# A change to a kernel

A Trainium2 kernel in raw Bass for eight cores. Each change is traced through the code before it is run; then its result is given, and at the end why.

## The inputs

From the reference program:

~~~python
D_MODEL = 1024
BATCH = 8
SEQ = 2048
DEPTH = 2
DEC_BATCH = 128
DEC_SEQ = 1
PAST_LEN = 16384
D_MIX = D_MODEL
D_A = 3 * D_MIX // 8
D_C = 3 * D_MIX // 8
D_B = D_MIX - D_A - D_C
POOL_WINDOWS = (2, 4, 8, 16)
N_POOL_GROUPS = len(POOL_WINDOWS)
POOL_GROUP_DIM = D_B // N_POOL_GROUPS
POOL_STATE = max(POOL_WINDOWS) - 1
CONV_A_WIDTH = 31
CONV_C_WIDTH = 3
D_IN = 2 * D_A + D_B + 3 * D_C
D_FF = 4 * D_MODEL
D_PLE = 256
EPS = 1e-6
def setup_inputs(seed: int = 0) -> dict:
    key = jax.random.key(seed)
    ks = jax.random.split(key, 32)
    f32 = jnp.float32
    nrm = lambda k, shape, s: jax.random.normal(k, shape, f32) * s
    return {
        "x_prompt": nrm(ks[0], (BATCH, SEQ, D_MODEL), 1.0),
        "x_sample": nrm(ks[1], (DEC_BATCH, DEC_SEQ, D_MODEL), 1.0),
        "state_conv_a": nrm(ks[2], (DEPTH, DEC_BATCH, CONV_A_WIDTH - 1, D_A), 1.0),
        "state_pool": nrm(ks[3], (DEPTH, DEC_BATCH, POOL_STATE, D_B), 1.0),
        "state_conv_c": nrm(ks[4], (DEPTH, DEC_BATCH, CONV_C_WIDTH - 1, D_C), 1.0),
        "p_prompt": nrm(ks[5], (DEPTH, BATCH, SEQ, D_PLE), 1.0),
        "p_sample": nrm(ks[6], (DEPTH, DEC_BATCH, DEC_SEQ, D_PLE), 1.0),
        "norm_mix_g": 1.0 + nrm(ks[7], (DEPTH, D_MODEL), 0.05),
        "w_in": nrm(ks[8], (DEPTH, D_MODEL, D_IN), D_MODEL ** -0.5),
        "conv_a_w": nrm(ks[9], (DEPTH, CONV_A_WIDTH, D_A), CONV_A_WIDTH ** -0.5),
        "conv_a_b": nrm(ks[10], (DEPTH, D_A), 0.02),
        "ln_a_g": 1.0 + nrm(ks[11], (DEPTH, D_A), 0.05),
        "ln_a_b": nrm(ks[12], (DEPTH, D_A), 0.02),
        "pool_w": nrm(ks[13], (DEPTH, N_POOL_GROUPS, POOL_GROUP_DIM, POOL_GROUP_DIM), POOL_GROUP_DIM ** -0.5),
        "pool_scale": 1.0 + nrm(ks[14], (DEPTH, D_B), 0.1),
        "conv_c_w": nrm(ks[15], (DEPTH, CONV_C_WIDTH, D_C), CONV_C_WIDTH ** -0.5),
        "w_out": nrm(ks[16], (DEPTH, D_MIX, D_MODEL), D_MIX ** -0.5),
        "norm_mlp_g": 1.0 + nrm(ks[17], (DEPTH, D_MODEL), 0.05),
        "w_up": nrm(ks[18], (DEPTH, D_MODEL, D_FF), D_MODEL ** -0.5),
        "w_down": nrm(ks[19], (DEPTH, D_FF, D_MODEL), D_FF ** -0.5),
        "norm_ple_g": 1.0 + nrm(ks[20], (DEPTH, D_MODEL), 0.05),
        "w_ple_gate": nrm(ks[21], (DEPTH, D_MODEL, D_MODEL), D_MODEL ** -0.5),
        "w_ple_proj": nrm(ks[22], (DEPTH, D_PLE, D_MODEL), D_PLE ** -0.5),
        "final_norm_g": 1.0 + nrm(ks[23], (D_MODEL,), 0.05),
    }
~~~

## The kernel

This version passes the check below. Parts that the changes do not touch are left out, as marked.

~~~python
import numpy as np
from contextlib import ExitStack
import concourse.bass as bass
import concourse.mybir as mybir
from concourse.bass_utils import run_bass_kernel_spmd
F32 = mybir.dt.float32
BF16 = mybir.dt.bfloat16
ALU = mybir.AluOpType
AF = mybir.ActivationFunctionType
AX = mybir.AxisListType
NCORES = 8
D = 1024
# ... lines 13 to 15 left out
SEGW = 1040
# ... lines 17 to 20 left out
DEPTH = 2
# ... lines 22 to 24 left out
NSQ = 3
NQ, NDM = 24, 5
POOLED = ("mlp", "nx",)
UP_HEAD, PLE_HEAD, OUT_HEAD = 4, 3, 3
# ... lines 29 to 31 left out
    def __init__(self, idx, seg, li, s0, ph, ns=0):
        self.idx, self.li, self.s0, self.ph, self.ns = idx, li, s0, ph, ns
        self.lo, self.wp = s0 * 128, ph * 128
        self.w, self.h0 = self.wp + ns, seg * 1024 + s0 * 128
SEG_TILES = [
# ... lines 37 to 39 left out
PASSES = [(l, seg) for l in range(DEPTH) for seg in range(2)]
LAST = len(PASSES) - 1
def phase_order(ph, n, tiles, s_tail=0, r_head=0):
    out = [(ph, m, t) for t in tiles for m in range(r_head)]
    out += [(ph, m, t) for m in range(r_head, n - s_tail) for t in tiles]
    tail = list(range(n - s_tail, n))
    for t in tiles:
        out += [(ph, m, t) for m in (tail[::-1] if t is tiles[-1] else tail)]
    return out
def norm_tiles(n):
    return SEG_TILES[PASSES[n + 1][1]] if n < LAST else SEG_TILES[0]
def pass_steps(n):
    l, seg = PASSES[n]
    tiles = SEG_TILES[seg]
    main = phase_order("out", 8, tiles, r_head=OUT_HEAD)
    main += phase_order("up", 32, tiles, r_head=UP_HEAD)
# ... lines 56 to 74 stand in the diff
        if ph in norm_of and (ph != "ple" or n == LAST):
# ... lines 76 to 95 stand in the diff
    if n < LAST:
        spots = spots[:len(spots) * 5 // 8]
    for k, (c, t) in enumerate(nx):
        after[spots[k * len(spots) // len(nx)]].append(("nm" if n < LAST else "fo", "nx", c, t))
    out = []
# ... lines 101 to 107 stand in the diff
        return [("sq", "nx", c, t) for c in range(8)]
    def rest(t):
        return [("sum", "nx", c, t) for c in range(8)] + [("norm", "nx", 0, t)] + [("nm", "nx", c, t) for c in range(8)]
    out = [s for c in range(8) for s in (("sq", "nx", c, t_a), ("sum", "nx", c, t_a))] + rest(t_a)[8:]
    out += [("u", "", i, t_a) for i in range(2)] + [("a", "", 0, t_a)] + squares(t_b)[:NSQ] + [("a", "", j, t_a) for j in (1, 2)]
    out += [s for c in range(8) for s in ([("sq", "nx", c, t_b)] if c >= NSQ else []) + [("sum", "nx", c, t_b)]] + rest(t_b)[8:]
    return out + [("u", "", i, t_b) for i in range(2)] + [("a", "", j, t_b) for j in range(3)]
def later_steps(n):
    tiles, past = SEG_TILES[PASSES[n][1]], SEG_TILES[PASSES[n - 1][1]]
    out = [("u", "", 0, t) for t in tiles] + TAIL[n - 1] + [("u", "", 1, t) for t in tiles]
    rows = [("np", "ple", c, t) for t in past for c in range(8)]
    steps = [("a", "", j, t) for j in range(3) for t in tiles]
    for i, step in enumerate(steps):
        out += rows[i * len(rows) // len(steps):(i + 1) * len(rows) // len(steps)] + [step]
    return out + [("gate", "", m, t) for m in range(2) for t in past]
STEPS, TAIL = zip(*(pass_steps(n) for n in range(LAST + 1)))
A_STEPS = [later_steps(n) if n else first_steps() for n in range(LAST + 1)]
MIX_ORDER = [5, 6, 7, 3, 4, 0, 1, 2]
class Marks:
# ... lines 127 to 133 left out
    def inc(self, name, *key, by=1):
        self.now[name] = self.now.get(name, 0) + by
        self.made[(name,) + key] = self.now[name]
        return self.sem(name), by
    def dma(self, name, *key):
        return self.inc(name, *key, by=16)
# ... lines 140 to 144 left out
    def wait_ge(self, name, *key):
        v = self.marks.value((name,) + key)
        if self.past.get(name, 0) < v:
            self.eng.wait_ge(self.marks.sem(name), v)
            self.past[name] = v
# ... lines 150 to 159 left out
class Builder:
# ... lines 161 to 165 left out
        return self.nc.dram_tensor(name, list(shape), F32, kind="ExternalInput").ap()
    def dram_out(self, name, shape):
        return self.nc.dram_tensor(name, list(shape), F32, kind="ExternalOutput").ap()
# ... lines 169 to 181 left out
        self.wd = {
            "w_in": di("w_in", [DEPTH, 17, 128, 1024]), "w_out": di("w_out", [DEPTH, 8, 128, 1024]),
            "w_up": di("w_up", [DEPTH, 32, 128, 1024]), "w_down": di("w_down", [DEPTH, 32, 128, 1024]),
            "w_pg": di("w_pg", [DEPTH, 8, 128, 1024]), "w_pp": di("w_pp", [DEPTH, 4, 128, 512]),
        }
        self.sca = di("sca", [DEPTH, NS_TOK, 30, DA]); self.spl = di("spl", [DEPTH, NS_TOK, 15, DB])
        self.scc = di("scc", [DEPTH, NS_TOK, 2, DC])
# ... lines 189 to 192 left out
        self.nas = do("nas", [DEPTH, NS_TOK, 29, DA]); self.nps = do("nps", [DEPTH, NS_TOK, 14, DB])
        self.ncs = do("ncs", [DEPTH, NS_TOK, 1, DC])
        self.nan = do("nan", [DEPTH, 128, 3, NS_TOK]); self.npn = do("npn", [DEPTH, 128, 2, NS_TOK])
        self.ncn = do("ncn", [DEPTH, 128, 3, NS_TOK])
    def alloc(self):
        nc, sb = self.nc, self.sb
        self.M = Marks(nc, self.es, self.counted)
        self.H = sb("H", [128, 8, TP], F32)
        self.N = sb("N", [128, 8, SEGW], BF16)
        self.R = sb("R", [128, 32 * SEGW], BF16)
        self.HID = self.R[:, :].rearrange("p (c t) -> p c t", c=32)
        at = {"R": 0}
        def carve(home, shape, dt, lo=None):
# ... lines 206 to 208 left out
            if lo is None:
                lo = at[home]
# ... lines 211 to 222 left out
        self.SPL = carve("R", [2, NS_TOK, 15], F32, lo=3 * SEGW * 2)
        self.CAWT = carve("R", [3, 31], F32, lo=5 * SEGW * 2 + 5760)
        self.SCA = carve("R", [3, NS_TOK, 30], F32, lo=5 * SEGW * 2)
        self.NP = carve("R", [8, SEGW], BF16)
        sums = at["R"]
        early = 8 * SEGW * 2
        self.UTW = {first: [carve("R", [8, 130], F32, lo=(early if first else sums) + i * 4160) for i in range(4)]
                    for first in (True, False)}
        self.YQ = carve("R", [NQ, 128], F32)
        self.YM = carve("R", [NQ, 128], BF16, lo=at["R"])
        self.YSQ = carve("R", [NQ, 128], BF16)
        self.GQ = carve("R", [NQ, 4 + 128], BF16, lo=at["R"])
        self.V = carve("R", [10, 128], F32)
        self.T = carve("R", [8, 128], F32)
        self.SIG = [carve("R", [512], F32) for _ in range(2)]
        self.STA = carve("R", [3, 48], F32)
# ... lines 239 to 244 stand in the diff
        self.NXS = self.PT[:, :, :].rearrange("p c t -> p (c t)").bitcast(F32)
        self.WT = self.PT[:, :, :].rearrange("p c t -> p (c t)")[:, 0:NQ * NDM * 8 * 2].bitcast(F32)
        self.PRM = sb("PRM", [128, NPARAM], F32)
        self.LNH = sb("LNH", [128, 12], F32)
        self.CST = sb("CST", [128, 4], F32)
        self.MSK = sb("MSK", [128, 16], F32)
# ... lines 251 to 254 left out
        self.PW = sb("PW", [128, DEPTH, 2, 128], BF16)
# ... lines 256 to 272 left out
        self.PB = [self.es.enter_context(nc.psum_tensor("pb%d" % i, [128, 512], F32)) for i in range(8)]
        self.bank_of = {}
        self.worder, self.wdone = [], {}
        self.rings()
    def rings(self):
# ... lines 278 to 285 left out
        sig, sq = ring(self.sig_of, 2), ring(self.sq_of, NSQ)
        for n, (l, seg) in enumerate(PASSES):
            for what, kind, m, t in A_STEPS[n]:
                if what == "a":
                    sig(("glu", n, m, t.idx), ("glu", n, m, t.idx))
                elif what == "gate":
                    sig(("ple", n - 1, m, t.idx), ("h", "ple", n - 1, m, t.idx))
                elif what == "sq":
                    sq((kind, n - 1, m, t.idx), ("sum", kind, n - 1, m, t.idx))
            for what, j, t in self.mix_order(n):
                if what == "c":
                    sig(("cc", n, j, t.idx), ("v", n, j, t.idx))
                elif what == "gate":
                    sig(("ple", n - 1, j, t.idx), ("h", "ple", n - 1, j, t.idx))
            for what, kind, m, t in STEPS[n] + (TAIL[n] if n == LAST else []):
                if what == "sq":
                    added = kind in POOLED and m < 7
                    sq((kind, n, m, t.idx), ("pooled", kind, n, m, t.idx) if added else ("sum", kind, n, m, t.idx))
                elif what == "gate":
                    sig(("ple", n - 1, m, t.idx), ("h", "ple", n - 1, m, t.idx))
                elif what == "ple":
                    sig(("ple", n, m, t.idx), ("h", "ple", n, m, t.idx))
    def mix_order(self, n):
        seg = PASSES[n][1]
        tiles = SEG_TILES[seg]
# ... lines 311 to 317 stand in the diff
    def u_rows(self, n):
        return self.UTW[n == 0][0:2]
    def window_rows(self, n):
        return self.UTW[n == 0][2:4]
    def col(self, at):
        return self.PRM[:, at:at + 1]
    def gain(self, kind, n, c):
        l = PASSES[n][0]
        if kind == "mlp":
            return self.col(P_GMLP + l * 8 + c)
        if kind == "ple":
            return self.col(P_GPLE + l * 8 + c)
        if kind == "fin" or n == LAST:
            return self.col(P_GFIN + c)
        return self.col(P_GMIX + PASSES[n + 1][0] * 8 + c)
    def root(self, kind, n, t):
        if kind == "mlp":
            return self.RS[:, t.lo:t.lo + t.w]
        return self.PB[self.bank_of[("ss", kind, n, t.idx)]][:, 0:t.w]
    def pe_program(self):
        nc, M = self.nc, self.M
        pe = Side(M, nc.tensor)
        holder, rest, slots, open_ = [None] * 8, list(range(8)), {}, {}
        def bank(key, freed_by, keep=False):
            b = rest.pop(0)
            if not keep:
                rest.append(b)
            if holder[b] is not None:
                pe.wait_ge(*holder[b])
            holder[b] = freed_by
            self.bank_of[key] = b
            return self.PB[b]
        def weight(name, n, i):
            key = (name, n, i)
            if key not in slots:
                slots[key] = len(self.worder)
                self.worder.append(key)
                pe.wait_ge("w%d" % (slots[key] % NSLOT), slots[key])
            return slots[key]
        def project(key, freed_by, i, rhs, cols, order=range(8), k0=0):
            pb = bank(key, freed_by)
            order = list(order)
            for at, k in enumerate(order):
                ins = nc.tensor.matmul(pb[:, 0:cols], self.WS[i % NSLOT][:, k0 + k, :], rhs(k),
                                       start=(at == 0), stop=(at == len(order) - 1))
            ins.then_inc(*M.inc("mm", *key))
            self.wdone[i] = key
        def side_by_side(groups, rhs, cols, ks, part):
            for key, freed_by, i in groups if part != "last" else []:
                open_[key] = bank(key, freed_by)
            for at, k in enumerate(ks):
                moving = rhs(k)
                for key, freed_by, i in groups:
# ... lines 371 to 373 left out
                    if end:
                        ins.then_inc(*M.inc("mm", *key))
                        self.wdone[i] = key
        def sums(kind, n, c, t):
            at = self.sum_count.get((kind, n, t.idx), 0)
# ... lines 379 to 387 left out
            pb = self.PB[self.bank_of[("ss", kind, n, t.idx)]]
# ... lines 389 to 391 left out
            else:
                pe.wait_ge("sq", kind, n, c, t.idx)
            nc.tensor.matmul(pb[:, 0:t.w], self.ONB[:], self.SQ[self.sq_of[(kind, n, c, t.idx)][0]][:, 0:t.w],
                             start=(at == 0), stop=(at == 7 or added)).then_inc(*M.inc("sum", kind, n, c, t.idx))
# ... lines 396 to 398 left out
        def mix_rows(n, t):
            pe.wait_ge("n", "nx", n - 1, 7, t.idx)
            return lambda k: self.N[:, k, t.lo:t.lo + t.w]
        def a_step(n, what, kind, m, t):
# ... lines 403 to 413 left out
            elif what == "u":
# ... lines 415 to 417 left out
                elif m == 0:
                    def rows(k):
                        pe.wait_ge("n", "nx", n - 1, k, t.idx)
# ... lines 421 to 424 left out
        def conv(n, g):
            pb = bank(("conv", n, g), ("yq", n, g))
            pe.wait_ge("diag", PASSES[n][0], g // 2)
            pe.wait_ge("glu_past", n)
            pe.wait_ge("gq%d" % (g // 2), n)
            for a in range(4):
                q = g * 4 + a
                for dm in range(NDM):
                    ins = nc.tensor.matmul(pb[:, a * 128:(a + 1) * 128], self.DG[:, q, dm, :], self.GQ[:, q, 4 - dm:132 - dm],
                                           start=(dm == 0), stop=(dm == NDM - 1))
            ins.then_inc(*M.inc("mm", "conv", n, g))
        def ln_sums(n, g):
            if g == 0:
                bank(("ln_s", n), ("xm", n, 2), keep=True)
                bank(("ln_q", n), ("var", n), keep=True)
            pe.wait_ge("ysq", n, g)
            for a in range(4):
                q = g * 4 + a
                ins = nc.tensor.matmul(self.PB[self.bank_of[("ln_s", n)]][:, 0:128], self.BKF[:], self.YQ[:, q, :],
                                       start=(q == 0), stop=(q == NQ - 1))
            if g == 5:
                ins.then_inc(*M.inc("mm", "ln_s", n))
            for a in range(4):
                q = g * 4 + a
                ins = nc.tensor.matmul(self.PB[self.bank_of[("ln_q", n)]][:, 0:128], self.BKB[:], self.YSQ[:, q, :],
# ... lines 450 to 457 stand in the diff
            for j in range(3):
                ins = nc.tensor.matmul(pb[:, 0:16], self.ONF[:], self.YAS[:, j, :], start=(j == 0), stop=(j == 2))
            ins.then_inc(*M.inc("mm", "ln_ss", n))
            pb = bank(("ln_qs", n), ("var_s", n))
            pe.wait_ge("ys_s", n, 2)
            for j in range(3):
                ins = nc.tensor.matmul(pb[:, 0:16], self.ONB[:], self.YSS[:, j, :], start=(j == 0), stop=(j == 2))
            ins.then_inc(*M.inc("mm", "ln_qs", n))
        def pool_map(n, tiles):
            for i in range(2):
                for t in tiles:
                    pb = bank(("pool", n, i, t.idx), ("mix_b", n, i, t.idx))
                    pe.wait_ge("pld", n, i)
                    if t.ns:
                        pe.wait_ge("pls", n, i)
                    nc.tensor.matmul(pb[:, 0:t.w], self.PW[:, PASSES[n][0], i, :], self.MIX[:, 3 + i, t.lo:t.lo + t.w],
                                     start=True, stop=True).then_inc(*M.inc("mm", "pool", n, i, t.idx))
        def gates(n, *ms):
            for m in ms if n >= 0 else []:
                for t in SEG_TILES[PASSES[n][1]]:
# ... lines 478 to 494 stand in the diff
                            ln_sums_samples(n)
                if j == 2:
                    pool_map(n, tiles)
# ... lines 498 to 503 stand in the diff
            def rows(k):
                if k < 3:
                    pe.wait_ge("mix_a%d" % k, n)
                    if t.ns:
                        pe.wait_ge("mix_as", n, k)
                elif k < 5:
# ... lines 510 to 512 left out
                return self.MIX[:, k, t.lo:t.lo + t.w]
            return rows
        def out(n, m, t):
            tiles = SEG_TILES[PASSES[n][1]]
            def groups(tile):
                return [(("out", n, c, tile.idx), ("h", "out", n, c, tile.idx), weight("w_out", n, c)) for c in range(OUT_HEAD)]
            if m >= OUT_HEAD:
                project(("out", n, m, t.idx), ("h", "out", n, m, t.idx), weight("w_out", n, m), out_rows(n, t), t.w, MIX_ORDER)
            elif m == 0 and t in tiles[:2]:
# ... lines 522 to 524 left out
                side_by_side(groups(t), out_rows(n, t), t.w, MIX_ORDER[5:], "last")
            elif m == 0:
                side_by_side(groups(t), out_rows(n, t), t.w, MIX_ORDER, "all")
        def up(n, m, t):
            def rows(k):
                pe.wait_ge("np", n, k, t.idx)
# ... lines 531 to 536 left out
            project(("up", n, m, t.idx), ("hid", n, m, t.idx), weight("w_up", n, m), rows, t.w)
        def down(n, what, m, t):
            key = "down", n, m, t.idx
            if what == "lo":
                bank(key, ("h", "down", n, m, t.idx))
                pe.wait_ge("hid", n, 31, t.idx)
            pb = self.PB[self.bank_of[key]]
            for kq in ((0, 1) if what == "lo" else (2, 3)):
                i = weight("w_down", n, m * 4 + kq)
                self.wdone[i] = key if what == "hi" else ("down_lo", n, m, t.idx)
                for k in range(8):
                    ins = nc.tensor.matmul(pb[:, 0:t.w], self.WS[i % NSLOT][:, k, :], self.HID[:, kq * 8 + k, t.lo:t.lo + t.w],
                                           start=(kq == 0 and k == 0), stop=(kq == 3 and k == 7))
            ins.then_inc(*M.inc("mm", *(key if what == "hi" else ("down_lo", n, m, t.idx))))
        def gate(n, m, t, ahead):
            def rows(k):
# ... lines 553 to 560 stand in the diff
                i = weight("w_pg", n, m)
                project(("pg", n, m, t.idx), ("sg_ple", n, m, t.idx), i, rows, t.w)
                proj(m)
                return
            groups = [(("pg", n, c, t.idx), ("sg_ple", n, c, t.idx), weight("w_pg", n, c)) for c in range(PLE_HEAD)]
            if m == 0:
                side_by_side(groups, rows, t.w, range(4), "first")
            elif m == 1:
                side_by_side(groups, rows, t.w, range(4, 8), "last")
            else:
                for c in range(PLE_HEAD):
                    proj(c)
# ... lines 573 to 581 stand in the diff
            elif what == "up":
                up(n, m, t)
# ... lines 584 to 590 stand in the diff
        for n, (l, seg) in enumerate(PASSES):
            for s in A_STEPS[n]:
                a_step(n, *s)
            if n == 0:
                pe.wait_ge("pw_in")
                pe.wait_ge("blocks")
            mixing(n, seg)
            for s in STEPS[n] + (TAIL[n] if n == LAST else []):
                step(n, *s)
    def act_program(self):
        nc, M = self.nc, self.M
        act = Side(M, nc.scalar)
        def psum(*key):
            act.wait_ge("mm", *key)
            return self.PB[self.bank_of[key]]
        def ring(bufs, of, key):
            i, held = of[key]
            if held is not None:
                act.wait_ge(*held)
            return bufs[i]
        def square(kind, n, c, t):
            q = ring(self.SQ, self.sq_of, (kind, n, c, t.idx))
            act.wait_ge(*h_label(kind, n, c, t))
            nc.scalar.activation(q[:, 0:t.w], self.H[:, c, t.h0:t.h0 + t.w], AF.Square).then_inc(*M.inc("sq", kind, n, c, t.idx))
        def inverse(kind, n, t):
            r = self.root(kind, n, t)
            act.wait_ge("sum", kind, n, self.sum_end[(kind, n, t.idx)], t.idx)
            pb = self.PB[self.bank_of[("ss", kind, n, t.idx)]]
            nc.scalar.activation(r, pb[:, 0:t.w], AF.Ln, bias=self.CST[:, 0:1]).then_inc(*M.inc("lnv", kind, n, t.idx))
            act.wait_ge("lnv", kind, n, t.idx)
            nc.scalar.activation(r, r, AF.Exp, scale=-1.0 if kind == "mlp" else -0.5).then_inc(*M.inc("rs", kind, n, t.idx))
        def u_copy(n, i, t):
            pb = psum("u", n, i, t.idx)
# ... lines 624 to 627 left out
        def ln(n, seg):
            for sfx, bank, m2, rstd, cols in (("", "ln_s", self.M2, self.RSTD, 128),
                                              ("_s", "ln_ss", self.LNS[:, 0, :], self.LNS[:, 1, :], 16))[:1 + seg]:
                nc.scalar.activation(m2, psum(bank, n)[:, 0:cols], AF.Square).then_inc(*M.inc("m2" + sfx, n))
# ... lines 632 to 635 left out
        def silu(n, l, j):
# ... lines 637 to 657 left out
        def mixing(n, l, seg):
            for what, j, t in self.mix_order(n):
# ... lines 660 to 663 left out
                elif what == "c":
                    cc = ring(self.SIG, self.sig_of, ("cc", n, j, t.idx))
                    nc.scalar.copy(cc[:, 0:t.w], psum("cc", n, j, t.idx)[:, 0:t.w]).then_inc(*M.inc("cc", n, j, t.idx))
# ... lines 667 to 679 left out
        def step(n, what, kind, m, t):
# ... lines 681 to 684 left out
            elif what == "out":
                act.wait_ge("h", "out", n, m, t.idx)
                nc.scalar.activation(self.N[:, m, t.lo:t.lo + t.w], self.H[:, m, t.h0:t.h0 + t.w], AF.Copy,
                                     scale=self.gain("mlp", n, m)).then_inc(*M.inc("np", n, m, t.idx))
            elif what == "up":
# ... lines 690 to 692 left out
                pb = self.PB[self.bank_of[("up", n, m, t.idx)]]
                nc.scalar.activation(self.HID[:, m, t.lo:t.lo + t.w], pb[:, 0:t.w], AF.Square).then_inc(*M.inc("hid", n, m, t.idx))
# ... lines 695 to 700 left out
        for n, (l, seg) in enumerate(PASSES):
            for what, kind, m, t in A_STEPS[n]:
# ... lines 703 to 706 left out
                elif what == "a":
                    pb = psum("ag", n, m, t.idx)
                    s = ring(self.SIG, self.sig_of, ("glu", n, m, t.idx))
                    nc.scalar.activation(s[:, 0:t.w], pb[:, 0:t.w], AF.Tanh, scale=0.5).then_inc(*M.inc("sg", n, m, t.idx))
# ... lines 711 to 717 left out
    def dve_program(self):
        nc, M = self.nc, self.M
        dve = Side(M, nc.vector)
        def psum(*key):
            dve.wait_ge("mm", *key)
# ... lines 723 to 732 left out
        def normed(kind, n, c, t):
            buf = self.N if kind == "nx" else self.NP
            if kind == "nx":
                dve.wait_ge(*h_label(kind, n, c, t))
            scaled(kind, n, c, t, buf[:, c, t.lo:t.lo + t.w]).then_inc(*M.inc("n", kind, n, c, t.idx))
        def final(kind, n, c, t):
            scaled(kind, n, c, t, self.H[:, c, t.h0:t.h0 + t.w]).then_inc(*M.inc("fo", kind, n, c, t.idx))
# ... lines 740 to 764 left out
        def states(n, l, j):
            dve.wait_ge("glu", n, j, SEG_TILES[1][-1].idx)
            chained(nc.vector.tensor_scalar(self.STA[:, j, :], self.STA[:, j, :], 0.5, None, op0=ALU.mult))
            dve.wait_ge("st_in", n)
            tmp = self.RS[:, 0:480].rearrange("p (b k) -> p b k", b=16)
            chained(nc.vector.tensor_tensor(tmp, self.SCA[:, j, :, :],
                                            self.CAWT[:, j, 0:30].unsqueeze(1).broadcast_to([128, 16, 30]), op=ALU.mult))
            chained(nc.vector.tensor_reduce(self.YAS[:, j, :], tmp, axis=AX.X, op=ALU.add))
            chained(nc.vector.scalar_tensor_tensor(self.YAS[:, j, :], self.STA[:, j, 32:48], self.CAWT[:, j, 30:31],
                                                   self.YAS[:, j, :], op0=ALU.mult, op1=ALU.add))
            nc.vector.tensor_scalar(self.YAS[:, j, :], self.YAS[:, j, :], self.col(P_CAB + l * 3 + j), None, op0=ALU.add
                                    ).then_inc(*M.inc("ya_s", n, j))
            dve.wait_ge("ya_s", n, j)
            nc.vector.tensor_tensor(self.YSS[:, j, :], self.YAS[:, j, :], self.YAS[:, j, :], op=ALU.mult
                                    ).then_inc(*M.inc("ys_s", n, j))
# ... lines 780 to 794 left out
            nc.vector.scalar_tensor_tensor(self.RSTD, psum("ln_q", n)[:, 0:128], float(D) / DA, self.M2, op0=ALU.mult,
                                           op1=ALU.subtract).then_inc(*M.inc("var", n))
# ... lines 797 to 826 left out
        def pool_samples(n):
            for i in range(2):
                dve.wait_ge("us", n, i, SEG_TILES[1][-1].idx)
# ... lines 830 to 847 left out
        def gated_x(n, j, t):
            cc = self.SIG[self.sig_of[("cc", n, j, t.idx)][0]]
            dve.wait_ge("cc", n, j, t.idx)
            cx = psum("cx", n, j, t.idx)
            if t.ns:
                nc.vector.tensor_tensor(self.STV[:, j, 2:18], cx[:, t.wp:t.w], cc[:, t.wp:t.w], op=ALU.mult)
            cx, cc = (a[:, 0:t.wp].rearrange("p (s m) -> p s m", s=t.ph) for a in (cx, cc))
            nc.vector.tensor_tensor(self.V[:, 2 + t.s0:2 + t.s0 + t.ph, :], cx, cc, op=ALU.mult).then_inc(*M.inc("v", n, j, t.idx))
        def conv_c(n, l, seg, j):
            w0, w1, w2 = (self.col(P_CCW + l * 9 + k * 3 + j) for k in range(3))
            dve.wait_ge("v", n, j, SEG_TILES[seg][-1].idx)
# ... lines 859 to 880 left out
            dve.wait_ge("mix_c", n, j, SEG_TILES[seg][-1].idx)
        def gated_ple(n, m, t):
            g = self.SIG[self.sig_of[("ple", n, m, t.idx)][0]][:, 0:t.w]
            h = self.H[:, m, t.h0:t.h0 + t.w]
            dve.wait_ge("sg_ple", n, m, t.idx)
            nc.vector.scalar_tensor_tensor(g, g, 1.0, psum("pp", n, m, t.idx)[:, 0:t.w], op0=ALU.add, op1=ALU.mult
                                           ).then_inc(*M.inc("gated", n, m, t.idx))
            dve.wait_ge("gated", n, m, t.idx)
            nc.vector.scalar_tensor_tensor(h, g, 0.5, h, op0=ALU.mult, op1=ALU.add).then_inc(*M.inc("h", "ple", n, m, t.idx))
        def gates(n, *ms):
            for m in ms if n >= 0 else []:
                for t in SEG_TILES[PASSES[n][1]]:
                    gated_ple(n, m, t)
        def mixing(n, l, seg):
            tiles = SEG_TILES[seg]
            for g in range(6):
                if g == 4 and seg == 0:
                    for j in range(3):
                        dve.wait_ge("gq%d" % j, n)
                    nc.vector.tensor_copy(self.GC[:], self.GQ[:, :, 128:132]).then_inc(*M.inc("gc", n))
# ... lines 901 to 906 stand in the diff
                samples_centred(n)
            for j in range(3):
                centred(n, j)
            for t in tiles[1:]:
                gated_x(n, 0, t)
            for j in range(3):
# ... lines 913 to 920 left out
            gates(n - 1, 2, 3)
            gated_a(n, 0)
            gated_x(n, 1, tiles[0])
            gated_a(n, 1)
            for t in tiles[1:]:
# ... lines 926 to 929 left out
            gated_a(n, 2)
            if seg == 1:
                samples_gated(n)
            for t in tiles:
                gated_x(n, 2, t)
            conv_c(n, l, seg, 2)
# ... lines 936 to 944 stand in the diff
                normed(kind, n, m, t)
            elif what == "fo":
                final(kind, n, m, t)
            elif what == "out":
                h = self.H[:, m, t.h0:t.h0 + t.w]
                nc.vector.tensor_tensor(h, h, psum("out", n, m, t.idx)[:, 0:t.w], op=ALU.add).then_inc(*M.inc("h", "out", n, m, t.idx))
            elif what == "up":
                pb = psum("up", n, m, t.idx)[:, 0:t.w]
                nc.vector.tensor_scalar(pb, pb, 0.0, None, op0=ALU.max).then_inc(*M.inc("relu", n, m, t.idx))
            elif what == "hi":
                r = self.root("mlp", n, t)
                pb = psum("down", n, m, t.idx)[:, 0:t.w]
                h = self.H[:, m, t.h0:t.h0 + t.w]
                dve.wait_ge("rs", "mlp", n, t.idx)
                chained(nc.vector.tensor_tensor(pb, pb, r, op=ALU.mult))
                nc.vector.tensor_tensor(h, h, pb, op=ALU.add).then_inc(*M.inc("h", "down", n, m, t.idx))
                if n == 1 and t.li == 0 and 1 <= m <= 3:
# ... lines 962 to 980 left out
        nc.vector.tensor_scalar(self.PRM[:, P_QG:NPARAM], self.PRM[:, P_QG:NPARAM], 0.5, None, op0=ALU.mult).then_inc(*M.inc("halves"))
        past(0, 0)
        for n, (l, seg) in enumerate(PASSES):
            if n > 0:
                past(n, seg)
            for what, kind, m, t in A_STEPS[n]:
# ... lines 987 to 997 stand in the diff
                        states(n, l, m)
                    if seg == 1 and t is SEG_TILES[1][-1] and m == 0:
                        history_sums(n)
                    if n > 0 and t is SEG_TILES[seg][-1] and m == 1:
                        window_means(n, seg, 1)
                if n == 0 and what == "nm" and m == 7 and t is SEG_TILES[0][0]:
# ... lines 1004 to 1012 left out
            for s in STEPS[n] + (TAIL[n] if n == LAST else []):
                step(n, *s)
    def pool_program(self):
        nc, M = self.nc, self.M
        pool = Side(M, nc.gpsimd)
        count = [0]
        def load(i):
            name, n, at = self.worder[i]
            if i >= NSLOT:
                pool.wait_ge("mm", *self.wdone[i - NSLOT])
            k = 4 if name == "w_pp" else 8
            nc.gpsimd.dma_start(out=self.WS[i % NSLOT][:, 0:k, :],
                                in_=self.wd[name][PASSES[n][0], at].rearrange("p (k n) -> p k n", k=k)
                                ).then_inc(*M.dma("w%d" % (i % NSLOT), i))
        def load_p(n):
# ... lines 1028 to 1030 left out
            pool.wait_ge("pooled", "nx", n, 7, norm_tiles(n)[-1].idx)
            lo, wide = seg * 1024, SEGW if seg else 1024
            nc.gpsimd.dma_start(out=self.PT[:, :, 0:wide], in_=self.pt[l][:, :, lo:lo + wide]).then_inc(*M.dma("pt_in", n))
# ... lines 1034 to 1037 left out
        def windows(n, i):
            l, seg = PASSES[n]
            u, (t2, t4) = self.u_rows(n)[i], self.window_rows(n)
            pool.wait_ge("us", n, i, SEG_TILES[seg][-1].idx)
# ... lines 1042 to 1063 left out
        def add_squares(kind, n, c, t):
            acc = (self.RS if kind == "mlp" else self.NXS)[:, t.lo:t.lo + t.w]
            sq = self.SQ[self.sq_of[(kind, n, c, t.idx)][0]][:, 0:t.w]
            pool.wait_ge("sq", kind, n, c, t.idx)
            if kind == "nx" and c == 0 and n == 0:
                pool.wait_ge("diag", 0, 2)
            if kind == "nx" and c == 0 and n > 0:
                pool.wait_ge("mm", "pp", n - 1, 7, SEG_TILES[PASSES[n - 1][1]][-1].idx)
            if c == 0:
                ins = nc.gpsimd.tensor_copy(acc, sq)
            else:
                pool.wait_ge("pooled", kind, n, c - 1, t.idx)
                ins = nc.gpsimd.tensor_tensor(sq if c == 7 else acc, acc, sq, op=ALU.add)
            ins.then_inc(*M.inc("pooled", kind, n, c, t.idx))
        added = {}
        for n in range(LAST + 1):
            behind = 0
            for what, kind, m, t in STEPS[n]:
                if what in ("out", "up"):
                    behind = max(behind, self.worder.index(("w_" + what, n, m)) + NSLOT)
                elif what == "sq" and kind in POOLED:
                    added.setdefault(behind, []).append((kind, n, m, t))
        load(0)
        load(1)
        pool.wait_ge("x_in7", 0)
        for i in range(2, NSLOT):
            load(i)
        nc.gpsimd.dma_start(out=self.PW[:], in_=self.pw).then_inc(*M.dma("pw_in"))
        begin = [self.worder.index(("w_in", n, 6)) for n in range(LAST + 1)]
        for i in range(NSLOT, len(self.worder)):
# ... lines 1094 to 1099 stand in the diff
                windows(begin.index(i - 14), 0)
            load(i)
            for squares in added.get(i, []):
                add_squares(*squares)
    def sp_program(self):
        nc, M = self.nc, self.M
        sp = Side(M, nc.sync)
        def load_x(t):
            for c in range(8):
                nc.sync.dma_start(out=self.H[:, c, t.h0:t.h0 + t.w], in_=self.xt[:, c, t.h0:t.h0 + t.w]
                                  ).then_inc(*(M.dma("x_in%d" % c, t.idx) if t.idx == 0 else M.dma("x_in_t%d" % t.idx)))
        def shuffle(n, j):
            gd = self.gd[n, j]
            sp.wait_ge("glu", n, j, SEG_TILES[PASSES[n][1]][-1].idx)
            nc.sync.dma_start(out=gd.rearrange("(s p m) -> p s m", s=8, p=128),
                              in_=self.MIX[:, j, 0:1024].rearrange("p (s m) -> p s m", s=8)).then_inc(*M.dma("gd", n, j))
            sp.wait_ge("gd", n, j)
            nc.sync.dma_start(out=self.GQ[:, j * 8:j * 8 + 8, 4:132], in_=gd.rearrange("(p q m) -> p q m", p=128, q=8)
                              ).then_inc(*M.dma("gq%d" % j, n))
        def shuffle_back(n, j):
            yd = self.yd[n, j]
            sp.wait_ge("ym", n, j)
            nc.sync.dma_start(out=yd.rearrange("(p q m) -> p q m", p=128, q=8), in_=self.YM[:, j * 8:j * 8 + 8, :]
                              ).then_inc(*M.dma("yd", n, j))
            sp.wait_ge("yd", n, j)
            nc.sync.dma_start(out=self.MIX[:, j, 0:1024].rearrange("p (s m) -> p s m", s=8),
                              in_=yd.rearrange("(s p m) -> p s m", s=8, p=128)).then_inc(*M.dma("mix_a%d" % j, n))
        def new_states(n, l):
            sp.wait_ge("stu", n, 1)
            nc.sync.dma_start(out=self.npp[l], in_=self.STU[:, :, 0:16]).then_inc(*M.dma("so_out", n, 2))
            nc.sync.dma_start(out=self.npn[l], in_=self.STU[:, :, 16:32]).then_inc(*M.dma("so_out", n, 3))
            sp.wait_ge("stv", n, 2)
            sp.wait_ge("v", n, 2, SEG_TILES[1][-1].idx)
            nc.sync.dma_start(out=self.ncp[l], in_=self.STV[:, :, 0:2]).then_inc(*M.dma("so_out", n, 4))
            nc.sync.dma_start(out=self.ncn[l], in_=self.STV[:, :, 2:18]).then_inc(*M.dma("so_out", n))
        nc.sync.dma_start(out=self.PRM[:], in_=self.prm).then_inc(*M.dma("prm_in"))
        nc.sync.dma_start(out=self.BKF[:], in_=self.blk).then_inc(*M.dma("blk_in"))
        nc.sync.dma_start(out=self.MSK[:], in_=self.msk).then_inc(*M.dma("blk_in"))
        load_x(SEG_TILES[0][0])
        sp.wait_ge("x_in7", 0)
        nc.sync.dma_start(out=self.WT, in_=self.wt[0]).then_inc(*M.dma("wt_in", 0))
        load_x(SEG_TILES[0][1])
        for n, (l, seg) in enumerate(PASSES):
            if seg == 1:
                sp.wait_ge("mm", "down", n - 1, 7, SEG_TILES[0][-1].idx)
                nc.sync.dma_start(out=self.SCA[:], in_=self.scat[l]).then_inc(*M.dma("st_in", n, 0))
                nc.sync.dma_start(out=self.SPL[:], in_=self.splt[l]).then_inc(*M.dma("st_in", n, 1))
                nc.sync.dma_start(out=self.CAWT[:], in_=self.caw[:, l]).then_inc(*M.dma("st_in", n, 2))
# ... lines 1148 to 1173 stand in the diff
                    nc.sync.dma_start(out=self.yt[:, :, t.h0:t.h0 + t.w], in_=self.H[:, :, t.h0:t.h0 + t.w]).then_inc(*M.dma("y_out"))
                elif what == "fo" and kind == "fin":
                    c = slice(m, m + 1)
                    sp.wait_ge("fo", kind, n, m, t.idx)
                    nc.sync.dma_start(out=self.yt[:, c, t.h0:t.h0 + t.w], in_=self.H[:, c, t.h0:t.h0 + t.w]).then_inc(*M.dma("y_out"))
        sp.wait_ge("shift_out")
        sp.wait_ge("so_out", LAST)
        sp.wait_ge("y_out")
    def build(self):
        self.declare()
        self.sum_count, self.sum_end = {}, {}
        self.end_chunk = {(what, n, t.idx): m for n in range(LAST + 1) for what, kind, m, t in STEPS[n] if not kind}
# ... lines 1186 to 1199 left out
def kernel(x_prompt, x_sample, state_conv_a, state_pool, state_conv_c, p_prompt, p_sample,
# ... lines 1201 to 1266 left out
    def tail(a, keep):
# ... lines 1268 to 1271 left out
    nas, nps, ncs = (np.concatenate([np.concatenate([np.asarray(rs[c][k]), rows(rs[c][q])[:, :, None, :]], axis=2)
# ... lines 1273 to 1275 left out
    return tuple(np.ascontiguousarray(o, dtype=np.float32) for o in out)
~~~

## The check

Each version is built for the chip and then run in the instruction-level simulator with its race detector on. The run must end, and the outputs must be finite and agree with the reference within bounds. A version can fail by a data race, a semaphore race, a deadlock, NaN or inf, wrong values, a read of memory that it has not written, or a refusal by the build. The simulator fills memory that was never written with NaN and refuses most reads of bytes that still belong to an earlier tile. The race detector takes semaphore waits and drains, with what follows from them, as order. Queue order serves between TensorE's matmuls and transposes, except in the row-tile case below; on another engine it does not order a compute instruction's write after an earlier compute instruction's read, whatever the distance. It also counts as data races, when nothing orders them, two engines on one PSUM bank and 32-partition quadrant, reads included; two matmuls from different row tiles of one tiling mode into one bank and quadrant; and two Pool instructions in which different Q7 cores both read or both write the same 16 partitions, the cores being counted from each operand's start partition. A wait on an engine's compute instruction covers its earlier compute instructions. Most reads of SBUF or PSUM bytes last written under another tensor's name are refused, padding included.

## Change 1, to the kernel above

~~~diff
--- before.py
+++ after.py
@@ -56,19 +56,18 @@
     for ph, m, t in phase_order("down", 8, tiles, s_tail=1):
         main += [("lo", m, t), ("hi", m, t)]
     if n == LAST:
-        main += phase_order("ple", 8, tiles, r_head=PLE_HEAD, s_tail=2)
+        main += [("ple", m, t) for t in tiles for m in range(8)]
     if n > 0:
         ups = [i for i, s in enumerate(main) if s[0] == "up"][0]
         main[ups:ups] = [("gate", m, t) for m in (6, 7) for t in SEG_TILES[PASSES[n - 1][1]]]
-    after = [[] for _ in main]
-    tail, last = [], []
+    after = [[] for _ in range(len(main) + 1)]
     def later(i, lag):
         cols = lag * 512
         while cols > 0 and i < len(main):
             i += 1
             if i < len(main):
                 cols -= main[i][2].w
-        return after[i] if i < len(main) else tail
+        return min(i, len(main))
     norm_of = {"out": ("mlp", 0, 2), "hi": ("ple", 0, 1), "ple": ("fin", 1, 2)}
     seen = {}
     for i, (ph, m, t) in enumerate(main):
@@ -76,20 +75,25 @@
             kind, a, b = norm_of[ph]
             seen[(kind, t.idx)] = seen.get((kind, t.idx), 0) + 1
             done = seen[(kind, t.idx)] == 8
-            later(i, a).append(("sq", kind, m, t))
+            after[later(i, a)].append(("sq", kind, m, t))
             place = later(i, 8 if kind in POOLED else b)
             if done or kind not in POOLED:
-                place.append(("sum", kind, m, t))
+                after[place].append(("sum", kind, m, t))
+            if done:
+                after[place].append(("norm", kind, m, t))
             if done and kind == "fin":
-                last += [("norm", kind, m, t)] + [("fo", kind, c, t) for c in range(8)]
-            elif done:
-                place.append(("norm", kind, m, t))
+                for c in range(8):
+                    after[min(place + 1 + c, len(main))].append(("fo", kind, c, t))
+            if done and kind == "ple" and n == LAST:
+                for c in range(8):
+                    at = main.index(("ple", c, tiles[t.li - 1])) if t.li else place
+                    after[at].append(("np", kind, c, t))
     nx = [(c, t) for t in norm_tiles(n) for c in range(8)]
     ups = [i for i, (ph, m, t) in enumerate(main) if ph == "up" and m >= 8]
     for (c, t), i in zip(nx, ups):
         after[i].append(("sq", "nx", c, t))
         if c == 7 or "nx" not in POOLED:
-            later(i, 6 if "nx" in POOLED else 2).append(("sum", "nx", c, t))
+            after[later(i, 6 if "nx" in POOLED else 2)].append(("sum", "nx", c, t))
     ends = max(i for i, s in enumerate(main) if s[0] == "up")
     after[ends] += [("norm", "nx", 0, t) for t in norm_tiles(n)]
     spots = [i for i, (ph, m, t) in enumerate(main) if ph == "hi"]
@@ -101,7 +105,7 @@
     for s, extra in zip(main, after):
         out.append((s[0], "", s[1], s[2]))
         out += extra
-    return out, tail + last
+    return out, after[-1]
 def first_steps():
     t_a, t_b = SEG_TILES[0]
     def squares(t):
@@ -239,6 +243,7 @@
         self.STU = carve("R", [2, 32], F32)
         self.STV = carve("R", [3, 18], F32)
         self.SCC = carve("R", [3, NS_TOK, 2], F32)
+        self.PPL = self.N[:, 0:4, 0:512].rearrange("p i (k c) -> p i k c", k=4)
         self.WS = [sb("WS%d" % i, [128, 8, 128], BF16) for i in range(NSLOT)]
         self.DG = sb("DG", [128, NQ, NDM, 128], BF16)
         self.PT = sb("PT", [128, 2, SEGW], BF16)
@@ -311,7 +316,11 @@
         def gates(*ms):
             return [("gate", m, t) for m in ms for t in SEG_TILES[PASSES[n - 1][1]]] if n else []
         out = [("square", g, None) for g in range(6)]
-        out += [("c", 0, tiles[0]), ("ln", 0, None)] + [("c", 0, t) for t in tiles[1:]] + [("silu", 0, None)] + gates(2, 3)
+        if n == 0:
+            out[4:4] = [("c", 0, t) for t in tiles]
+            out += [("ln", 0, None), ("silu", 0, None)]
+        else:
+            out += [("c", 0, tiles[0]), ("ln", 0, None)] + [("c", 0, t) for t in tiles[1:]] + [("silu", 0, None)] + gates(2, 3)
         out += [("c", 1, tiles[0]), ("silu", 1, None)] + [("c", 1, t) for t in tiles[1:]] + [("silu", 2, None)]
         out += [("silu_s", 0, None)] if seg else []
         return out + [("c", 2, t) for t in tiles] + [("pool", 0, None)] + gates(4, 5)
@@ -450,8 +459,6 @@
                                        start=(q == 0), stop=(q == NQ - 1))
             if g == 5:
                 ins.then_inc(*M.inc("mm", "ln_q", n))
-                rest.append(self.bank_of[("ln_s", n)])
-                rest.append(self.bank_of[("ln_q", n)])
         def ln_sums_samples(n):
             pb = bank(("ln_ss", n), ("xm_s", n))
             pe.wait_ge("ya_s", n, 2)
@@ -478,17 +485,26 @@
                     gate(n, m, t, False)
         def mixing(n, seg):
             tiles = SEG_TILES[seg]
+            def cc(j, t):
+                project(("cc", n, j, t.idx), ("cc", n, j, t.idx), weight("w_in", n, 11 + j), mix_rows(n, t), t.w)
+            def cx(j, t):
+                project(("cx", n, j, t.idx), ("v", n, j, t.idx), weight("w_in", n, 14 + j), mix_rows(n, t), t.w)
             for g in range(6):
+                if n == 0 and g == 4:
+                    for t in tiles:
+                        cc(0, t)
+                        cx(0, t)
                 conv(n, g)
                 if g >= 2:
                     ln_sums(n, g - 2)
             for j in range(3):
                 for t in tiles:
-                    rhs = mix_rows(n, t)
-                    project(("cc", n, j, t.idx), ("cc", n, j, t.idx), weight("w_in", n, 11 + j), rhs, t.w)
+                    if n > 0 or j > 0:
+                        cc(j, t)
                     if j == 0 and t is tiles[0]:
                         ln_sums(n, 4)
-                    project(("cx", n, j, t.idx), ("v", n, j, t.idx), weight("w_in", n, 14 + j), rhs, t.w)
+                    if n > 0 or j > 0:
+                        cx(j, t)
                     if j == 0 and t is tiles[0]:
                         ln_sums(n, 5)
                         if seg == 1:
@@ -498,6 +514,8 @@
                 for t in tiles:
                     project(("cb", n, j, t.idx), ("mix_c", n, j, t.idx), weight("w_in", n, 8 + j), mix_rows(n, t), t.w)
                 if j == 0:
+                    rest.append(self.bank_of[("ln_s", n)])
+                    rest.append(self.bank_of[("ln_q", n)])
                     gates(n - 1, 2, 3)
             gates(n - 1, 4, 5)
         def out_rows(n, t):
@@ -553,8 +571,16 @@
                 pe.wait_ge("n", "ple", n, k, t.idx)
                 return self.NP[:, k, t.lo:t.lo + t.w]
             def proj(c):
+                pe.wait_ge("pt_in", n)
+                if n == LAST:
+                    pe.wait_ge("last_pp")
+                    pb = bank(("pp", n, c, t.idx), ("gated", n, c, t.idx))
+                    for k in range(2):
+                        ins = nc.tensor.matmul(pb[:, 0:t.w], self.PPL[:, c // 2, 2 * (c % 2) + k, :], self.PT[:, k, t.lo:t.lo + t.w],
+                                               start=(k == 0), stop=(k == 1))
+                    ins.then_inc(*M.inc("mm", "pp", n, c, t.idx))
+                    return
                 ip = weight("w_pp", n, c // 2)
-                pe.wait_ge("pt_in", n)
                 project(("pp", n, c, t.idx), ("gated", n, c, t.idx), ip, lambda k: self.PT[:, k, t.lo:t.lo + t.w], t.w,
                         (0, 1), k0=2 * (c % 2))
             if m >= PLE_HEAD or not ahead:
@@ -573,9 +599,9 @@
         def step(n, what, kind, m, t):
             if what == "sum":
                 sums(kind, n, m, t)
-            elif what == "norm" and (kind in ("mlp", "fin") or kind == "ple" and n == LAST):
+            elif what == "norm" and kind == "mlp":
                 give_back(kind, n, t)
-            elif what in ("nm", "fo") and kind == "nx" and m == 7:
+            elif what in ("nm", "np", "fo") and m == 7:
                 give_back(kind, n, t)
             elif what == "out":
                 out(n, m, t)
@@ -584,7 +610,7 @@
             elif what in ("lo", "hi"):
                 down(n, what, m, t)
             elif what == "ple":
-                gate(n, m, t, True)
+                gate(n, m, t, t is SEG_TILES[PASSES[n][1]][0])
             elif what == "gate":
                 gate(n - 1, m, t, False)
         pe.wait_ge("consts")
@@ -901,6 +927,12 @@
                 if g == 0 and n > 0:
                     dve.wait_ge("pld", n, 0)
                 conv_out(n, l, g)
+                if n > 0 and 2 <= g < 2 + len(SEG_TILES[1 - seg]):
+                    gated_ple(n - 1, 1, SEG_TILES[1 - seg][g - 2])
+                if seg == 1 and g == 4:
+                    states(n, l, 2)
+            if seg == 0:
+                dve.wait_ge("gc", n)
             gated_x(n, 0, tiles[0])
             variance(n)
             if seg == 1:
@@ -936,9 +968,8 @@
             gates(n - 1, 4, 5)
         def step(n, what, kind, m, t):
             l, seg = PASSES[n]
-            if what == "norm" and kind == "ple" and n == LAST:
-                for c in range(8):
-                    normed(kind, n, c, t)
+            if what == "np":
+                normed(kind, n, m, t)
             elif what == "nm":
                 if t is norm_tiles(n)[0] and m == 0:
                     dve.wait_ge("mm", "up", n, 31, SEG_TILES[seg][-1].idx)
@@ -987,11 +1018,10 @@
                 if what in ("nm", "np"):
                     normed(kind, n - 1, m, t)
                 elif what == "gate":
-                    gated_ple(n - 1, m, t)
+                    if m == 0:
+                        gated_ple(n - 1, m, t)
                     if m == 0 and t is SEG_TILES[PASSES[n - 1][1]][-1]:
                         window_means(n, seg, 0)
-                        if seg == 1:
-                            states(n, l, 2)
                 elif what == "a":
                     glu(n, m, t)
                     if seg == 1 and t is SEG_TILES[1][-1] and m < 2:
@@ -1094,6 +1124,11 @@
             name, n, at = self.worder[i]
             if name == "w_down" and at == 24:
                 load_p(n)
+            if name == "w_down" and at == 8 and n == LAST:
+                pool.wait_ge("mm", "up", n, 31, SEG_TILES[PASSES[n][1]][-1].idx)
+                for k in range(4):
+                    nc.gpsimd.dma_start(out=self.PPL[:, k, :, :], in_=self.wd["w_pp"][PASSES[n][0], k].rearrange("p (k n) -> p k n", k=4)
+                                        ).then_inc(*M.dma("last_pp"))
             if i - 10 in begin:
                 windows(begin.index(i - 10), 1)
             if i - 14 in begin:
@@ -1148,26 +1183,24 @@
                 nc.sync.dma_start(out=self.SCC[:], in_=self.scct[l]).then_inc(*M.dma("st_in", n))
             for j in range(3):
                 shuffle(n, j)
-            if n == 0:
-                for t in SEG_TILES[1]:
-                    load_x(t)
-            for j in range(3 if n == 0 else 0):
-                shuffle_back(n, j)
-            for layer in range(DEPTH if n == 0 else 0):
-                nc.sync.dma_start(out=self.nas[layer], in_=self.sca[layer][:, 1:30, :]).then_inc(*M.dma("shift_out"))
-                nc.sync.dma_start(out=self.nps[layer], in_=self.spl[layer][:, 1:15, :]).then_inc(*M.dma("shift_out"))
-                nc.sync.dma_start(out=self.ncs[layer], in_=self.scc[layer][:, 1:2, :]).then_inc(*M.dma("shift_out"))
             if seg == 1:
                 sp.wait_ge("ya_s", n, 2)
                 nc.sync.dma_start(out=self.nap[l], in_=self.STA[:, :, 0:32]).then_inc(*M.dma("so_out", n, 0))
                 nc.sync.dma_start(out=self.nan[l], in_=self.STA[:, :, 32:48]).then_inc(*M.dma("so_out", n, 1))
-            for j in range(0 if n == 0 else 3):
+            for j in range(3):
                 shuffle_back(n, j)
+            if n == 0:
+                for t in SEG_TILES[1]:
+                    load_x(t)
             if seg == 1:
                 new_states(n, l)
             if n == 1:
                 sp.wait_ge("pooled", "nx", 1, 7, norm_tiles(1)[-1].idx)
                 nc.sync.dma_start(out=self.WT, in_=self.wt[1]).then_inc(*M.dma("wt_in", 1))
+            for layer in range(DEPTH if n == 1 else 0):
+                nc.sync.dma_start(out=self.nas[layer], in_=self.sca[layer][:, 1:30, :]).then_inc(*M.dma("shift_out"))
+                nc.sync.dma_start(out=self.nps[layer], in_=self.spl[layer][:, 1:15, :]).then_inc(*M.dma("shift_out"))
+                nc.sync.dma_start(out=self.ncs[layer], in_=self.scc[layer][:, 1:2, :]).then_inc(*M.dma("shift_out"))
             for what, kind, m, t in STEPS[n] + (TAIL[n] if n == LAST else []):
                 if what == "fo" and kind == "nx" and m == 7:
                     sp.wait_ge("fo", kind, n, m, t.idx)
~~~

### Trace

1. Hunks in order.
   - `pass_steps`: the last pass runs `ple` tile by tile; `after` gains a final slot; "np" and "fo" steps are placed singly.
   - `PPL`: a view of `N`, chunks 0:4, columns 0:512.
   - `mix_order`: for n == 0 both `c` 0 steps move ahead of squares 4 and 5.
   - `ln_sums`: the return of the ln_s and ln_q banks moves after the j == 0 `cb` projections.
   - PE `mixing`: `cc` and `cx` become helpers; n == 0 issues them at g == 4.
   - `proj`: the last pass reads `PPL` after `last_pp`.
   - PE `step`: `give_back` moves to "np"/"fo" with m == 7; `ahead` holds for the first tile only.
   - DVE `mixing`: `gated_ple(n - 1, 1, ...)` runs at g = 2, 3, ...; `states(n, l, 2)` at g == 4; a `gc` wait for seg 0.
   - DVE `step` and A_STEPS: the matching removals.
   - Pool: four `last_pp` DMAs.
   - SP: `shuffle_back` comes before `load_x`; the shift DMAs move to n == 1.

2. `PPL`: are these bytes free, and written before they are read? In the last pass `N` is written by ScalarE "out" steps and read by the `up` matmuls. Pool waits on `mm up 31` of the last tile, which covers PE's earlier reads. The later "nx" steps of that pass are "fo" and write `H`. Four DMAs take `last_pp` to 64, and `pe.wait_ge("last_pp")` asks for the total. Each DMA fills [128, 4, 128], and `2 * (c % 2) + k` stays in 0..3. The contents match what `w_pp` loads put in `WS`.

3. Does the new Pool wait stall what `up 31` needs? In the last pass the 16 "nx" squares sit on the first 16 `up` slots with m >= 8, so on m = 8..13 with three tiles. Their adds follow load index `up 13 + NSLOT` at the latest. `w_down` 8 is 27 entries after `up 13`. `H`, `N`, `R`, `DG` and `PT` take about 184,000 bytes of the 208 KiB usable, and a slot takes 2048, so NSLOT is well under 27. The adds come first.

4. Weights with `ple` tile by tile: eight `w_pg` chunks must stay loaded across all tiles. They are the last entries of `worder`, now that `w_pp` is gone in that pass. NSLOT must be at least 8: `first_steps` already holds two u and six a/g weights from t_a to t_b. Nothing evicts them.

5. n == 0 banks. With eight free banks: conv0..2 take 0, 1, 2; ln_s and ln_q keep 3 and 4; conv3 takes 5; cc and cx take 6, 7, 0, 1; conv4 takes 2; conv5 takes 5. The holders of 0, 1, 2 and 5 at reuse are the `yq` marks of conv0..3. DVE makes these before any `v`. `cb` then takes 6 and 7, held by `cc` and `v` of the first tile; that `v` needs `conv_out(5)` only. This order advances.

6. `states(n, l, 2)` at g == 4 reads `SCA` and `CAWT`. PE asks `ya_s` only in `ln_sums_samples`, after all six convolutions. SP waits `ya_s` after its three `shuffle` calls, and `shuffle_back` needs `ym`, later still. The aliases of `RS` during conv_out are in omitted lines.

7. `gated_ple(n - 1, 1, t)` now comes after `conv_out(n, l, g)` for g = 2 onward. It makes `gated`, the mark that frees a pp bank, and `h ple`, which frees a SIG buffer. The risk is that PE or ScalarE wants one of these before DVE reaches it.

8. ScalarE, n = 2 (seg 0, past = SEG_TILES[1]). A past segment is 1040 columns wide, and a bank holds 512, so it has three tiles a, b, c. `later_steps` ends with gates (0,a),(0,b),(0,c),(1,a),(1,b),(1,c). With two SIG buffers, (1,c) waits on `h ple 1 a`, made after `conv_out(2)`. PE issues conv2 before `ln_sums(0)` asks for `ysq`, so this alone does not close a cycle.

9. PE banks, n = 2. With `ahead` false each gate runs `project(("pg", ...))` and then `proj(m)`, two bank pops. The visible gate calls outside `ple` all pass False; the A-step call itself is left out, but its m = 0, 1 with m = 2 done later in `gates(n - 1, 2, 3)` only fits the same path. All "np" rows precede the gates, so the kept ss banks are back and eight rotate. Pops:
   - (0,a) 1, 2; (0,b) 3, 4; (0,c) 5, 6
   - (1,a) pg 7, pp 8
   - (1,b) pg 9, pp 10
   - (1,c) pg 11, pp 12

   `mixing` follows at once. Pop 13, conv0, reuses bank 5; conv1 reuses 6; conv2 reuses 7, freed by `sg_ple 1 a`. Then `ln_sums(n, 0)` with g == 0 keeps two banks: ln_s reuses 8, freed by `gated 1 a`, and ln_q reuses 9, freed by `sg_ple 1 b`. The first is made after `conv_out(2)`, whose matmuls are already issued, so both pass. conv3 is next and takes the bank of pop 10, the pp bank of (1,b). `bank` issues `pe.wait_ge(*holder[b])` with holder `("gated", 1, 1, b)`.

10. Who makes that mark? DVE at g = 3 runs `conv_out(n, l, 3)` and then `gated_ple(n - 1, 1, SEG_TILES[1 - seg][1])`. The body of `conv_out` is omitted, but the bank of conv g is freed by `("yq", n, g)`, so the copy for g = 3 consumes conv3's result. conv3 waits on PE for `gated 1 b`; DVE reaches `gated 1 b` only past `conv_out(3)`. Both queues are in order, so neither moves. With fewer rotating banks the clash comes sooner: seven would put conv2 on pop 8, whose mark follows `conv_out(2)`.

11. The same run for seg 1 (two past tiles): pops 1..8 are (0,a),(0,b),(1,a),(1,b). conv0..2 reuse 1, 2, 3; ln_s and ln_q reuse 4 and 5; conv3 reuses 6, pp (1,a), marked at g = 2. conv4 reuses 7. conv5 reuses 8, pp (1,b), marked at g = 3. So passes 1 and 3 go through and only pass 2 stops. Before the change these marks came from A_STEPS, ahead of every `conv_out`.

12. Remaining places. The later return of the ln banks in seg 1 leaves six rotating: cc_a, cx_a, ln_ss, ln_qs, then cc_b, cx_b and so on, each freed by a DVE or ScalarE step that precedes its reuse. The shift DMAs have their own buffers in DRAM and `shift_out` is still awaited. The first-tile `ahead` leaves 3 + 3 banks for the head.

13. Weighing: the cycle in steps 9 and 10 does not depend on timing, since it follows from bank order and queue order alone. No earlier fault showed in passes 0 and 1. The forecast is a hang at conv3 of pass 2, with PE waiting for `gated` of chunk 1, tile b, and DVE waiting for conv3.

Verdict before the run: it deadlocks (chance of passing: 8 in 100).

### Result

The version deadlocked.

~~~text
DeadlockException: Deadlock detected!
simulate(): machine quiescent with 5 timeline(s) still parked — deadlock:
  Core 0: DVE waits for PE, PE waits for DVE.
  Core 0: DVE is stuck at I-13963 (EventSemaphore, just before kernel.py:816): s_mm (Sem106) is 456 and must be >= 457. PE I-5242 (Matmult, kernel.py:442) would add 1, but comes 20 instructions after I-5222, where PE is stuck; 489 more instructions would add to it.
  Core 0: PE is stuck at I-5222 (EventSemaphore, just before kernel.py:442): s_gated (Sem142) is 20 and must be >= 21. DVE I-13966 (TensorScalarPtr, kernel.py:912) would add 1, but comes 3 instructions after I-13963, where DVE is stuck; 59 more instructions would add to it.
  Core 0: ACT is stuck at I-11529 (EventSemaphore, just before kernel.py:688): s_yq (Sem123) is 15 and must be >= 16. DVE I-13964 (TensorTensor, kernel.py:816) would add 1, but comes 1 instruction after I-13963, where DVE is stuck; 8 more instructions would add to it.
  Core 0: SP is stuck at I-16701 (EventSemaphore, just before kernel.py:1157): s_ym (Sem170) is 6 and must be >= 7. DVE I-14048 (TensorScalarPtr, kernel.py:834) would add 1, but comes 85 instructions after I-13963, where DVE is stuck; 5 more instructions would add to it.
  Core 0: PL is stuck at I-15970 (EventSemaphore, just before kernel.py:1054): s_mm (Sem106) is 456 and must be >= 464. PE I-5242 (Matmult, kernel.py:442) would add 1, but comes 20 instructions after I-5222, where PE is stuck; 489 more instructions would add to it.
~~~

## Trying a fix

Steps 9 and 10 found this cycle. PE wants `s_gated` 21: pass 0 gave 16, chunk 0 three and chunk 1 tile a one, so 21 is tile b of chunk 1. DVE, three instructions before it, wants `s_mm` 457, the mark of conv3.

~~~diff
--- before.py
+++ after.py
@@ -928,6 +928,6 @@
                     dve.wait_ge("pld", n, 0)
                 conv_out(n, l, g)
-                if n > 0 and 2 <= g < 2 + len(SEG_TILES[1 - seg]):
-                    gated_ple(n - 1, 1, SEG_TILES[1 - seg][g - 2])
+                if n > 0 and 1 <= g < 1 + len(SEG_TILES[1 - seg]):
+                    gated_ple(n - 1, 1, SEG_TILES[1 - seg][g - 1])
                 if seg == 1 and g == 4:
                     states(n, l, 2)
~~~

The chunk 1 gates now follow `conv_out` 1, 2 and 3. In pass 2, conv3 needs tile b's mark, made after conv2, and conv5 needs tile c's, made after conv3; both convolutions are already issued. `ln_s` needs tile a's mark, made after conv1. Passes 1 and 3 only get their marks earlier. No buffer moves. The risk is a second fault in pass 3, in the tile-by-tile `ple` steps and bank returns, which has not run yet. Chance of passing: 76 in 100.

The patched version passed the check.

The run confirms that the order 1, 2, 3 breaks the cycle and that the feared fault in pass 3 did not appear; the patched version was not run on a chip. The patch cures the fault. It adds no wait and moves three gates (two in passes 1 and 3) one convolution earlier, so the change's move of chunk 1 into the convolutions stays, one `conv_out` less deep. The other hunks passed together; none was tested alone.

## Why change 1 failed

In-order instruction streams must not wait on each other in a ring: a mark that frees a bank has to come, in its own queue, before any wait on the matmul that reuses the bank or on a later instruction of PE. The rule follows from the code and the message. The A_STEPS loop protected this before the change, since it made the chunk 1 marks ahead of every `conv_out` of the pass. A chip would hang too, since these are real semaphore waits; the Trainium skill's page on debugging hangs lists an unsatisfiable set of waits as a cause.

The trace in hindsight. The forecast of a hang was right, and for the right cause; steps 9 and 10 decided it. The message's other counts fit as well: the 59 further `s_gated` increments are 16 + 24 + 16 + 24 = 80, less 21, and `s_yq` at 15 is two passes of six plus convolutions 0 to 2.

Step 5 is too narrow in "needs `conv_out(5)` only": `gated_x` also waits for `cc` and the `cx` matmul, and DVE first waits for `gc`. Its conclusion stands.

Three tiles in seg 1 and the A-step gate call rested on left-out lines; the counts support both. Step 11 let passes 1 and 3 through. Pass 1 got through its six convolutions in the failing version, and the patched version ran pass 3 as well, with these gates one convolution earlier. No second fault appeared.

To carry over. When a consumer that frees a PSUM bank is moved later into another loop of its engine, follow the bank rotation with the largest tile count and check that each freeing mark precedes, in its queue, any wait on the matmul that reuses the bank or on anything that PE issues after it.
